# A change to a kernel

A Trainium2 kernel in raw Bass. Each change is traced through the code before it is run; then its result is given, and at the end why.

## The inputs

From the reference program:

~~~python
D_MODEL = 1024
BATCH = 1
SEQ = 1024
DEPTH = 2
GRID_W = 64
CTX_LEN = 256
CONV_W = 3
EPS = 1e-6
SC_CH = 512
FT_CH = 512
FT_GROUPS = 4
FT_GROUP_CH = FT_CH // FT_GROUPS
EVEN_IN = 3 * SC_CH + FT_CH
EVEN_OUT = SC_CH + FT_CH
ATT_HEADS = 8
ATT_KV_HEADS = 2
ATT_GROUP = ATT_HEADS // ATT_KV_HEADS
HEAD_DIM = 64
ATT_SCALE = HEAD_DIM ** -0.5
WINDOW = 128
BLOCK = 128
ROPE_THETA = 10000.0
ML_HEADS = 4
ML_QK_DIM = 64
ML_V_DIM = 128
ML_CHUNK = 64
ATT_Q = ATT_HEADS * HEAD_DIM
ATT_KV = ATT_KV_HEADS * HEAD_DIM
ML_QK = ML_HEADS * ML_QK_DIM
ML_V = ML_HEADS * ML_V_DIM
ODD_IN = ATT_Q + 2 * ATT_KV + 2 * ML_QK + 2 * ML_V + 4 * ML_HEADS
ODD_OUT = ATT_Q + ML_V
D_FF = 2816
N_EVEN = (DEPTH + 1) // 2
N_ODD = DEPTH // 2
kernel_name = "hybrid_conv_fourier_swa_mlstm_dit"
_drawn_inputs = setup_inputs
def setup_inputs(seed: int = 0) -> dict:
    key = jax.random.key(seed)
    ks = jax.random.split(key, 20)
    nrm = lambda k, shape, scale: jax.random.normal(k, shape, jnp.float32) * scale
    return {
        "x": nrm(ks[0], (BATCH, SEQ, D_MODEL), 1.0),
        "c": nrm(ks[1], (BATCH, D_MODEL), 1.0),
        "ctx": nrm(ks[2], (BATCH, CTX_LEN, D_MODEL), 1.0),
        "c_ctx": nrm(ks[3], (D_MODEL,), 1.0),
        "ada_w": nrm(ks[4], (DEPTH, D_MODEL, 6 * D_MODEL), 0.5 * D_MODEL ** -0.5),
        "ada_b": nrm(ks[5], (DEPTH, 6 * D_MODEL), 0.02),
        "norm_g": 1.0 + nrm(ks[6], (DEPTH, 2, D_MODEL), 0.02),
        "even_w_in": nrm(ks[7], (N_EVEN, D_MODEL, EVEN_IN), D_MODEL ** -0.5),
        "even_conv": nrm(ks[8], (N_EVEN, CONV_W, SC_CH), CONV_W ** -0.5),
        "even_w_out": nrm(ks[9], (N_EVEN, EVEN_OUT, D_MODEL), EVEN_OUT ** -0.5),
        "odd_w_in": nrm(ks[10], (N_ODD, D_MODEL, ODD_IN), D_MODEL ** -0.5),
        "odd_gate_b": jnp.array([0.0, 3.0, 0.0, 3.0], jnp.float32)[None, :, None] + nrm(ks[11], (N_ODD, 4, ML_HEADS), 0.1),
        "odd_q_g": 1.0 + nrm(ks[12], (N_ODD, HEAD_DIM), 0.02),
        "odd_k_g": 1.0 + nrm(ks[13], (N_ODD, HEAD_DIM), 0.02),
        "odd_sink": nrm(ks[14], (N_ODD, ATT_HEADS), 0.5),
        "odd_w_out": nrm(ks[15], (N_ODD, ODD_OUT, D_MODEL), ODD_OUT ** -0.5),
        "ffn_w_up": nrm(ks[16], (DEPTH, D_MODEL, 2 * D_FF), D_MODEL ** -0.5),
        "ffn_conv": nrm(ks[17], (DEPTH, CONV_W, D_FF), CONV_W ** -0.5),
        "ffn_w_down": nrm(ks[18], (DEPTH, D_FF, D_MODEL), D_FF ** -0.5),
    }
def setup_inputs(seed=0):
    import zlib
    import numpy as np
    out = dict(_drawn_inputs(seed))
    spreads = {}
    factors = {'odd_q_g': 8.0, 'odd_k_g': 8.0, 'odd_sink': 8.0}
    for name, (base, spread) in spreads.items():
        noise = np.random.default_rng([zlib.crc32(name.encode()), seed]).standard_normal(out[name].shape)
        drawn = base * np.exp(spread * noise) if base else spread * noise
        out[name] = __import__('jax').numpy.asarray(drawn.astype(out[name].dtype))
    for name, factor in factors.items():
        out[name] = (out[name] * factor).astype(out[name].dtype)
    return out
~~~

## The kernel

This version passes the check below. Parts that the changes do not touch are left out, as marked.

~~~python
import math
from contextlib import ExitStack
import numpy as np
import concourse.bass as bass
from concourse import mybir
F32 = mybir.dt.float32
F32R = mybir.dt.float32r
ALU = mybir.AluOpType
ACT = mybir.ActivationFunctionType
AX = mybir.AxisListType
P = 128
DM, KT = 1024, 8
SEQ, CTX = 1024, 256
TOK = SEQ + CTX
NT = TOK // P
BLOCKS = [(0, 512, 0), (512, 512, 0), (1024, 256, 1)]
# ... lines 17 to 21 left out
def program(nc, a):
    es = ExitStack()
    with es:
        def sb(name, shape, dt=F32, stack=None):
            return (stack or es).enter_context(nc.sbuf_tensor(name, shape, dt))
        def sem(name):
            return es.enter_context(nc.semaphore(name))
# ... lines 29 to 37 left out
        gcol = sb("gcol", [P, 30, 8])
# ... lines 39 to 45 left out
        den = sb("den", [P, 2, 4, 2])
# ... lines 47 to 85 left out
        with so:
# ... lines 87 to 93 left out
            with ExitStack() as s2:
# ... lines 95 to 99 left out
                with ExitStack() as s3:
                    kA = sb("kA", [P, TOK], F32, s3)
                    vAt = sb("vAt", [P, 12, P], F32, s3)
                    G = sb("G", [P, TOK], F32, s3)
# ... lines 104 to 111 left out
                with ExitStack() as s3:
                    C = sb("C", [P, 4, 129], F32, s3)
# ... lines 114 to 116 left out
                    XE = sb("XE", [P, 2, 4, P], F32, s3)
                    WT = sb("WT", [P, 2, 4, P], F32, s3)
# ... lines 119 to 137 left out
            with ExitStack() as s2:
                R_rst = sb("R_rst", [P, TOK], F32, s2)
                R_fl = sb("R_fl", [P, TOK], F32, s2)
                R_b = sb("R_b", [P, TOK], F32, s2)
                R_del = sb("R_del", [P, TOK], F32, s2)
                sb("fill6", [P, 4 * TOK], F32, s2)
                R_a = sb("R_a", [P, TOK], F32, s2)
                R_m = sb("R_m", [P, TOK], F32, s2)
                kMt = sb("kMt", [P, NT, 256], F32, s2)
        hsum = qA[:, :, :].rearrange("p a b -> p (a b)").rearrange("p (c v) -> p c v", c=8)
        COS, SIN = rtab[:, 0:1024], rtab[:, 1024:2048]
        ROT, BD = rtab[:, 2048:2176], rtab[:, 2176:2304]
        PS = es.enter_context(nc.psum_tensor("PS", [P, 8, 512], F32))
# ... lines 151 to 245 left out
        def ffn_loads(sp, F):
# ... lines 247 to 249 left out
            def one(j, n, dst, view):
                sp.wait_ge(s_lo, j - 1)
                slot = (F.sp + n) % 2
                sp.dma_start(dst[slot], view).then_inc(s_stage[slot], 16)
            one(F.job, 0, st3, up_view(0))
            st2 = [stage[:, s, :] for s in range(2)]
            with sp.Fori(0, PAIRS) as i:
                j = i * 6 + (F.job + 1)
                one(j, 1, st3, up_view(i * 256 + DFF))
                one(j + 1, 2, st3, up_view(i * 256 + P))
                one(j + 2, 3, st3, up_view(i * 256 + (DFF + P)))
                one(j + 3, 4, st2, down[bass.ds(i * 256, P), :])
# ... lines 262 to 271 stand in the diff
                for q, (wt, ht) in enumerate(((w_hi, h_hi), (w_hi, h_lo), (w_lo, h_hi))):
                    last = nc.tensor.matmul(PS[:, bank, 0:w], wt[:, wslot, k, :], ht[:, k, c0:c0 + w],
                                            start=(k == 0 and q == 0), stop=(k == KT - 1 and q == 2))
            last.then_inc(s_proj, 1)
# ... lines 276 to 327 left out
        def norm_cols(pe, q, n):
            c0, w, _ = BLOCKS[n]
# ... lines 330 to 365 left out
        def fourier_pe(pe, g, stage):
# ... lines 367 to 374 left out
            if stage < 2:
# ... lines 376 to 378 left out
                for j in range(5):
                    c0 = j * P if j < 4 else (516 if stage == 0 else 512)
                    dst = PS[:, 6, j * P:(j + 1) * P] if j < 4 else PS[:, 7, 0:P]
# ... lines 382 to 404 left out
        DOWN_BANK = (6, 7, 2)
        def ffn_pe(pe, F, ada_from=None):
# ... lines 407 to 417 left out
            def down(i, last=False):
# ... lines 419 to 422 left out
                for o in range(KT):
                    for n in range(nb):
                        c = o * nb + n
                        c0, w, _ = F.blocks[n]
# ... lines 427 to 430 left out
                        for f in range(2):
                            for wt, at_ in ((d_hi, a_hi), (d_hi, a_lo), (d_lo, a_hi)):
                                ins = nc.tensor.matmul(PS[:, DOWN_BANK[n], 0:w], wt[:, f, o * P:(o + 1) * P],
                                                       at_[:, f, c0:c0 + w], start=(mm == 0), stop=(mm == 5))
                                mm += 1
                        ins.then_inc(s_down, 1)
# ... lines 437 to 472 left out
            for c in range(KT * nb):
                n, o = divmod(c, KT)
                c0, w, _ = F.blocks[n]
# ... lines 476 to 479 left out
                for f in range(2):
                    for q, (wt, at_) in enumerate(((d_hi, a_hi), (d_hi, a_lo), (d_lo, a_hi))):
                        ins = nc.tensor.matmul(PS[:, c % 3, 0:w], wt[:, f, o * P:(o + 1) * P],
# ... lines 483 to 494 left out
        def hi_job(act, j, dst, used=None, slot=None, count=None):
# ... lines 496 to 506 left out
        def sq_act(act, q, k, n):
            c0, w, _ = BLOCKS[n]
# ... lines 509 to 568 left out
        def ffn_act(act, F, ada_from=None):
# ... lines 570 to 582 left out
            def gate(i, half, after=None):
                if not (isinstance(i, int) and i * 2 + F.fc0 + half == 0):
                    act.wait_ge(s_fc, i * 2 + (F.fc0 + half))
                for n in range(nb):
                    c0, w, _ = F.blocks[n]
# ... lines 588 to 598 left out
            def a_half(i, half):
                if half == 0 and not isinstance(i, int):
                    act.wait_ge(s_down, i * (KT * nb) + F.down)
                for n in range(nb):
                    c0, w, _ = F.blocks[n]
# ... lines 604 to 646 left out
        def chain(dve, ins):
            vn[0] += 1
            ins.then_inc(s_v, 1)
            dve.wait_ge(s_v, vn[0])
        def lo_job(dve, j, wslot):
            dve.wait_ge(s_hi, j + 1)
            nc.vector.tensor_tensor(w_lo[:, wslot, :, :], st3[j % 2], w_hi[:, wslot, :, :].bitcast(F32),
                                    ALU.subtract).then_inc(s_lo, 1)
        def ada_write(dve, j, slot=None, m=None):
            slot = j % 2 if slot is None else slot
            dve.wait_ge(s_asel, j + 1)
            if isinstance(j, int):
                dst, b = mod[:, j, :], cols[:, j:j + 1]
            else:
                dst, b = mod[:, bass.ds(j, 1), :], cols[:, bass.ds(j, 1)]
# ... lines 662 to 672 left out
        def sum_vec(dve, q, k, n):
            c0, w, _ = BLOCKS[n]
# ... lines 675 to 715 left out
        def fold(dve, u, e, o, half, last=False):
            nc.vector.tensor_copy(e[:, 0:half + 1:half], u[:, 0:half + 1:half])
            nc.vector.tensor_tensor(e[:, 1:half], u[:, 1:half], u[:, 2 * half - 1:half:-1], ALU.add)
            ins = nc.vector.tensor_tensor(o[:, 1:half], u[:, 1:half], u[:, 2 * half - 1:half:-1], ALU.subtract)
# ... lines 720 to 727 left out
        def fourier_vec(dve, g, last):
            y = Y[:, 4 + g, :]
            if not last:
# ... lines 731 to 733 left out
                nc.vector.tensor_tensor(y[:, 1023:512:-1], PS[:, 6, 1:512], QS[:, 1:512], ALU.add).then_inc(s_fy, 1)
# ... lines 735 to 738 left out
            nc.vector.tensor_tensor(y[:, 1279:1152:-1], PS[:, 6, 1:P], QS[:, 513:640], ALU.add).then_inc(s_fy, 1)
# ... lines 740 to 747 left out
        def add_residual(dve, bank, o, c0, w, gate_):
            nc.vector.scalar_tensor_tensor(X[:, o, c0:c0 + w], PS[:, bank, 0:w], gate_, X[:, o, c0:c0 + w],
                                           ALU.mult, ALU.add).then_inc(s_res, 1)
        def ffn_vec(dve, F, ada_from=None):
# ... lines 752 to 763 left out
            def conv(i, half):
# ... lines 765 to 768 left out
                for t_ in range(3):
                    tap = cols[:, bass.ds(f + (taps + FT * t_), 1)]
                    src = fpad[:, t_:t_ + F.cw]
                    if t_ == 0:
                        ins = nc.vector.tensor_scalar(fcv[:, 0:F.cw], src, tap, None, ALU.mult)
                    else:
                        ins = nc.vector.scalar_tensor_tensor(fcv[:, 0:F.cw], src, tap, fcv[:, 0:F.cw], ALU.mult, ALU.add)
                    if t_ < 2:
                        ins.then_inc(s_v, 1)
                        dve.wait_ge(s_v, i * 4 + (F.v0 + 2 * half + t_ + 1))
                    else:
                        ins.then_inc(s_fc, 1)
            def product(i, half):
                dve.wait_ge(s_fs, i * 2 + (F.fc0 + half + 1))
                for n in range(nb):
                    c0, w, _ = F.blocks[n]
# ... lines 785 to 789 left out
                    nc.vector.tensor_tensor(fcv[:, s0:s0 + w], fcv[:, s0:s0 + w], PS[:, 3 + n, 0:w],
                                            ALU.mult).then_inc(s_fp, 1)
            def product_lo(i, half):
                for n in range(nb):
                    c0, w, _ = F.blocks[n]
# ... lines 795 to 859 left out
        NODD = len(odd_tiles)
        J_ODD = J_FFN0 + 6 * PAIRS + 1
        odd_job = [J_ODD + n if n < 2 else J_ODD + n - 1 for n in range(NODD)]
        odd_job[2] = None
        J_OUT1 = J_ODD + NODD - 1
# ... lines 865 to 871 left out
        LAT = BLOCKS[:2]
# ... lines 873 to 908 left out
        s_O = sem("attention_out_ready")
        s_yA = sem("attention_hi")
        s_yV = sem("attention_lo")
        s_att = sem("attention_chain")
# ... lines 913 to 919 stand in the diff
        s_gt = sem("gate_rows_transposed")
        s_gc = sem("gate_columns_copied")
        s_mA = sem("mlstm_scores_ready")
        s_mB = sem("mlstm_exponents_made")
        s_mC = sem("mlstm_exponentiated")
        s_mD = sem("mlstm_weights_made")
        s_mE = sem("mlstm_out_ready")
        s_wv = sem("mlstm_values_weighted")
        s_mF = sem("mlstm_out_read")
        s_fT = sem("mlstm_out_transposed")
        s_fm = sem("mlstm_gated")
        s_fhi = sem("mlstm_mix_hi")
        s_flo = sem("mlstm_mix_lo")
# ... lines 933 to 939 left out
        def achain(act, ins):
            an[0] += 1
            ins.then_inc(s_act, 1)
# ... lines 943 to 947 left out
        def layer1_loads(sp):
# ... lines 949 to 970 left out
            sp.wait_ge(s_yV, 8)
            sp.dma_start(sel[:, :, :], a["row_select"]).then_inc(s_rst, 16)
            sp.dma_start(mm_mask[:, :, :], a["mlstm_masks"]).then_inc(s_rst, 16)
            for o in range(KT):
                if o == 2:
                    sp.wait_ge(s_flo, 8)
# ... lines 977 to 990 left out
        def layer1_pool(gp):
            for n, (dst, src) in enumerate((
# ... lines 993 to 995 left out
                gp.dma_start(dst, src).then_inc(s_small, 16)
# ... lines 997 to 1008 left out
            for u, (src, c0, _, _) in enumerate(rope_units):
                if u >= 2:
                    gp.wait_ge(s_rd, u - 1)
                gp.tensor_tensor(rt[u % 2][:, :], src, COS[:, c0:c0 + 512], ALU.mult).then_inc(s_rc, 1)
# ... lines 1013 to 1021 left out
            def block_copies(b, first):
# ... lines 1023 to 1032 left out
                if not first:
                    gp.wait_ge(s_ex, b * 16)
                gp.tensor_copy(rq_s[:, :, :], rq[:, 0:2, bass.ds(b * 8, 8)]).then_inc(s_slr, 1)
                if not first:
                    gp.wait_ge(s_O, b * 4)
                gp.tensor_copy(v_s[:, 0:3, :], vAt[:, bass.ds(b, 3), :]).then_inc(s_slv, 1)
            block_copies(0, True)
            with gp.Fori(1, 8) as b:
                block_copies(b, False)
# ... lines 1042 to 1047 stand in the diff
            for n in range(2, NODD):
                if odd_job[n] is None:
                    pe.wait_ge(s_gll, 1)
                else:
                    pe.wait_ge(s_lo, odd_job[n] + 1)
                for b in range(odd_nb[n]):
                    pe.wait_ge(s_pevA, PEV_ODD + odd_cum[n - 2] + min(b + 1, odd_nb[n - 2]))
                    block_mm(pe, BLOCKS[b], 3 * (n % 2) + b, (n + 1) % 2)
                if pend is not None:
# ... lines 1057 to 1068 left out
                pend = (n, V_TILES.index(n)) if n in V_TILES else None
            rope_pe(pe)
            att_pe(pe, 0, True)
            with pe.Fori(1, 8) as i:
                att_pe(pe, i, False)
            mlstm_pe(pe)
            for o in range(KT):
# ... lines 1076 to 1089 stand in the diff
            ffn_pe(pe, F1)
            for t in range(8):
                for half in range(2):
                    g = 2 * t + half
# ... lines 1094 to 1102 left out
        V_TILES = [n for n, (k, _) in enumerate(odd_tiles) if k in ("va", "vm")]
# ... lines 1104 to 1120 left out
        def rope_pe(pe):
# ... lines 1122 to 1124 left out
            for u, (src, c0, _, t) in enumerate(rope_units):
# ... lines 1126 to 1131 left out
                nc.tensor.matmul(PS[:, u % 2, :], ROT if t is None else rotg[:, :], src, start=True, stop=True).then_inc(s_ro, 1)
# ... lines 1133 to 1139 left out
        def att_pe(pe, i, first):
# ... lines 1141 to 1153 left out
            def outputs(g):
# ... lines 1155 to 1157 left out
                if g == 0:
                    pe.wait_ge(s_slv, i + 1)
                    if not first:
                        pe.wait_ge(s_yV, i)
# ... lines 1162 to 1168 left out
            for u in range(8):
# ... lines 1170 to 1172 left out
                if not (first and u < 2):
                    pe.wait_ge(s_pcA, i * 8 + (u - 1))
                if not (first and u < 1):
                    pe.wait_ge(s_pcV, i * 8 + u)
                for t in range(5):
                    dst = PS[:, 4 + u % 2, t * P:(t + 1) * P] if t < 4 else PS[:, 6, (u % 2) * P:(u % 2 + 1) * P]
                    last = nc.tensor.transpose(dst, pr[:, u % 3, t * P:(t + 1) * P], ident[:, :])
# ... lines 1180 to 1182 left out
            outputs(3)
        m_units = []
        for st_ in range(10):
            m_units.append((0, 8 + st_ if st_ < 2 else st_ - 2, st_ >= 2))
# ... lines 1187 to 1192 stand in the diff
            pe.wait_ge(s_yV, 8)
            for g in range(5):
                if g >= 3:
                    pe.wait_ge(s_gc, g - 2)
# ... lines 1197 to 1201 left out
            srcs = [R_a, R_fl, R_del]
# ... lines 1203 to 1214 left out
            pe.wait_ge(s_zr, 2)
# ... lines 1216 to 1225 left out
            for what, n in order:
                if what == "F":
                    c, at_ = finals[n]
                    pe.wait_ge(s_mF, at_ + 1)
                    if n:
                        pe.wait_ge(s_fm, n)
# ... lines 1232 to 1235 left out
                d, c, _ = m_units[n]
                o = m_out.index(n) if n in m_out else None
                if what == "A":
                    if o:
                        pe.wait_ge(s_mD, 2 * o)
# ... lines 1241 to 1248 left out
                    for h in range(4):
                        last = nc.tensor.matmul(PS[:, 2, h * P:(h + 1) * P], sel[:, 4 * d + h, :], R_b[:, cs], start=True, stop=True)
                    last.then_inc(s_mA, 1)
                else:
# ... lines 1253 to 1258 stand in the diff
                        pe.wait_ge(s_mF, n - 1)
                        for h in range(4):
                            r0 = 64 * (h % 2)
                            dst = PS[:, nb0 + h % 2, (h // 2) * 129:(h // 2 + 1) * 129]
                            nc.tensor.matmul(dst, WT[:, d, h, :], vMt[:, c, h, :], start=True, stop=False)
                            nc.tensor.matmul(dst, qt[r0:r0 + 64, d, h // 2, :], C[r0:r0 + 64, 2 * d + h // 2, :], start=False, stop=True)
                    for h in range(4):
                        r0 = 64 * (h % 2)
                        last = nc.tensor.matmul(PS[r0:r0 + 64, nb0 + h // 2, 258:387], kMt[:, c, h * 64:h * 64 + 64],
# ... lines 1268 to 1270 left out
            pe.wait_ge(s_mF, MF_END)
            pe.wait_ge(s_fm, 7)
            for h in range(4):
                last = nc.tensor.transpose(PS[:, 7, h * P:(h + 1) * P], hsum[:, c, h * P:(h + 1) * P], ident[:, :])
            last.then_inc(s_fT, 1)
        def layer1_act(act):
# ... lines 1277 to 1279 left out
            for n, (kind, t) in enumerate(odd_tiles):
                if 1 <= n and n + 1 < NODD:
                    used = PR_ODD + (5 if n == 1 else odd_cum[n])
                    if odd_job[n + 1] is None:
                        act.wait_ge(s_gw, 8 * 16)
                        act.wait_ge(s_proj, used)
                        nc.scalar.activation(w_hi[:, n % 2, :, :], gw[:, :, :], ACT.Copy).then_inc(s_ghl, 1)
# ... lines 1287 to 1290 left out
                for b in range(odd_nb[n]):
                    c0, w, _ = BLOCKS[b]
                    if b == 0 and n in (4, 6, 8):
# ... lines 1294 to 1296 left out
                        nc.scalar.activation(kt[:, 0:w_], PS[:, 7, 0:w_], ACT.Sqrt, bias=eps_t[:, 0:1], scale=1.0 / 64).then_inc(s_kr, 1)
# ... lines 1298 to 1311 left out
                    if n in V_TILES and V_TILES.index(n) and b == 0:
                        act.wait_ge(s_vt, 3 * V_TILES.index(n))
                    act.wait_ge(s_proj, PR_ODD + (2 * b + n + 1 if n < 2 else odd_cum[n] + b + 1))
                    src = PS[:, 3 * (n % 2) + b, 0:w]
                    if kind == "g":
                        ins = nc.scalar.activation(G[:, c0:c0 + w], src, ACT.Identity, bias=gate_b[:, 0:1])
                    elif kind == "om":
                        ins = nc.scalar.activation(oM[:, t, c0:c0 + w], src, ACT.Sigmoid)
                    elif kind == "km":
                        ins = nc.scalar.activation(kM[:, t, c0:c0 + w], src, ACT.Copy, scale=0.125)
                    else:
                        dst = {"ka": kA[:, c0:c0 + w], "qa": qA[:, t, c0:c0 + w] if b < 2 else None, "va": vtmp[:, c0:c0 + w],
                               "vm": vtmp[:, c0:c0 + w], "qm": qM[:, t % 2, c0:c0 + w] if b < 2 else None}[kind]
                        ins = nc.scalar.activation(dst, src, ACT.Copy)
                    ins.then_inc(s_pevA, 1)
            act.wait_ge(s_proj, PR_OUT1)
            act.wait_ge(s_pevA, PEV_ODD + odd_cum[-1])
            for u, (src, _, _, t) in enumerate(rope_units[2:]):
# ... lines 1330 to 1333 left out
            nc.scalar.activation(rq[:, 2, :], PS[:, 2, 0:64], ACT.Sqrt, bias=eps_t[:, 0:1], scale=1.0 / 64).then_inc(s_rr, 1)
            att_act(act, 0, True)
            act.wait_ge(s_rd, 10)
            achain(act, nc.scalar.activation(lnr[64:128, :], G[64:128, :], ACT.Abs))
            achain(act, nc.scalar.activation(lnr[64:128, :], lnr[64:128, :], ACT.Exp, scale=-1.0))
            nc.scalar.activation(lnr[64:128, :], lnr[64:128, :], ACT.Ln, bias=ones[64:128, 0:1]).then_inc(s_g1, 1)
            with act.Fori(1, 8) as i:
# ... lines 1341 to 1350 stand in the diff
                    sq_act(act, 3, o, n)
            root_act(act, 3, 0)
            root_act(act, 3, 1)
            h_act(act, 3, 0, {3: lambda: hi_job(act, F1.job + 1, w_hi[:, 1 - F1.ws, :, :], PR_FFN1)})
            h_act(act, 3, 1)
            ffn_act(act, F1)
            for g in range(0, 16, 2):
                act.wait_ge(s_oT, g + 1)
                nc.scalar.activation(out_tm[:, g // 2, 0:512], PS[:, g % 6, :], ACT.Copy).then_inc(s_ocA, 1)
        def out_hi(act, o):
            j = J_OUT1 + o
            act.wait_ge(s_wo[j % 2], 32 * (sum(1 for x in range(o + 1) if (J_OUT1 + x) % 2 == j % 2)))
            hi_job(act, j, w_hi[:, o % 2, :, :], PR_OUT1 - odd_nb[-1] if o == 0 else PR_OUT1 + 2 * (o - 1))
        def att_act(act, i, first):
# ... lines 1365 to 1373 left out
            for u in range(8):
                act.wait_ge(s_pt, i * 8 + (u + 1))
                g = u // 2
                if not (first and g < 2):
                    act.wait_ge(s_O, i * 4 + (g - 1))
                nc.scalar.activation(pT[:, g % 2, 0:4, (u % 2) * P:(u % 2 + 1) * P],
                                     PS[:, 4 + u % 2, :].rearrange("p (t q) -> p t q", t=4), ACT.Copy).then_inc(s_pcA, 1)
                if u + 2 < 8:
                    exps(u + 2)
        def att_hi(act, i):
            act.wait_ge(s_O, i * 4)
            nc.scalar.activation(h_hi[:, 0:4, bass.ds(i * P - P, P)], PS[:, 7, :].rearrange("p (j q) -> p j q", j=4),
                                 ACT.Copy).then_inc(s_yA, 1)
        def mlstm_act(act):
            act.wait_ge(s_yV, 8)
            for g in range(5):
                act.wait_ge(s_gt, g + 1)
                for q in range(4):
# ... lines 1392 to 1401 stand in the diff
                if g < 4:
                    cnt = 8 if g < 3 else 6
                    src = PS[:, g % 2, 0:cnt * 64].rearrange("p (s d r) -> p s d r", s=cnt, d=2)[:, :, :, 0:4]
                    nc.scalar.activation(gcol[:, 8 * g:8 * g + cnt, :].rearrange("p s (d r) -> p s d r", d=2), src,
                                         ACT.Copy).then_inc(s_gc, 1)
                else:
                    nc.scalar.activation(dec_bc[:, :, :], PS[:, 2, 0:40].rearrange("p (d c) -> p d c", d=4), ACT.Copy).then_inc(s_gc, 1)
            act.wait_ge(s_gc, 10)
            def values(n):
                d, c, _ = m_units[n]
                if n >= 2:
                    act.wait_ge(s_mE, n - 1)
                for h in range(4):
                    nc.scalar.activation(wv[:, d, h, :], vMt[:, c, h, :], ACT.Copy,
                                         scale=gcol[:, 10 + c, 4 * d + h:4 * d + h + 1]).then_inc(s_wv, 1)
            act.wait_ge(s_ones, 5)
            def final_hi(i):
                c = finals[i][0]
                act.wait_ge(s_fm, i + 1)
                nc.scalar.activation(h_hi[:, 4:8, c * P:(c + 1) * P], gated(c), ACT.Copy).then_inc(s_fhi, 1)
            for n in range(len(m_units) + 1):
                for i, (_, at_) in enumerate(finals):
                    if at_ + 3 == n:
                        final_hi(i)
                if n < len(m_units):
                    d, c, out = m_units[n]
                    values(n)
                    if out:
# ... lines 1430 to 1435 stand in the diff
        def gated(c):
            return hsum[:, c, :].rearrange("p (h t) -> p h t", h=4)
        def layer1_vec(dve):
            for n in range(3):
# ... lines 1440 to 1445 left out
            for n in range(1, NODD):
                if n + 1 < NODD and odd_job[n + 1] is None:
# ... lines 1448 to 1452 left out
                if n in (4, 6, 8):
# ... lines 1454 to 1457 left out
                    nc.vector.scalar_tensor_tensor(kA[:, k0:k0 + w_], kA[:, k0:k0 + w_], head_g[:, 1:2], kt[:, 0:w_],
                                                   ALU.mult, ALU.mult).then_inc(s_kn, 1)
                if n - 1 in V_TILES:
                    q = V_TILES.index(n - 1)
                    for g, (t0, cnt) in enumerate(V_GROUPS):
                        dve.wait_ge(s_vt, 3 * q + g + 1)
                        src = PS[:, 6 + (3 * q + g) % 2, 0:cnt * P].rearrange("p (t c) -> p t c", t=cnt)
                        if q == 0:
                            r0 = (1, 5, 10)[g]
                            dst = vAt[:, r0:r0 + cnt, :]
                        else:
                            dst = vMt[:, t0:t0 + cnt, q - 1, 0:P]
                        nc.vector.tensor_copy(dst, src).then_inc(s_vc, 1)
# ... lines 1471 to 1475 left out
            nc.vector.tensor_scalar(rotg[:, :], ROT, head_g[:, 0:1], None, ALU.mult).then_inc(s_rg, 1)
            chain(dve, nc.vector.tensor_scalar(nsink[:, :], sink[:, :], -1.0, None, ALU.mult))
            for u, (_, c0, dst, t) in enumerate(rope_units):
# ... lines 1479 to 1483 left out
                if t is None:
                    nc.vector.tensor_tensor(dst, rt[u % 2][:, :], rt[2][:, :], ALU.add).then_inc(s_rd, 1)
                else:
                    dve.wait_ge(s_rq, u - 1)
                    nc.vector.scalar_tensor_tensor(dst, rt[u % 2][:, :], head_g[:, 0:1], rt[2][:, :], ALU.mult, ALU.add).then_inc(s_rd, 1)
            dve.wait_ge(s_rr, 1)
            chain(dve, nc.vector.reciprocal(rq[:, 1, :], rq[:, 2, :]))
            nc.vector.tensor_scalar(rq[:, 0, :], rq[:, 1, :], 0.125, None, ALU.mult).then_inc(s_ri, 1)
            dve.wait_ge(s_ri, 1)
            nc.vector.tensor_scalar(rq[:, 1, :], rq[:, 0, :], -1.0, None, ALU.mult).then_inc(s_ri, 1)
            dve.wait_ge(s_amk, 16)
            att_vec(dve, 0, 0, True)
            with dve.Fori(1, 7) as i:
                att_vec(dve, i, 1, False)
            att_vec(dve, 7, 2, False)
# ... lines 1499 to 1508 stand in the diff
                    if o == 0 and n == 0:
                        dve.wait_ge(s_back, 32)
                    dve.wait_ge(s_proj, PR_OUT1 + 2 * o + n + 1)
# ... lines 1512 to 1517 left out
            h_vec(dve, 3, 0, {6: lambda: lo_job(dve, F1.job + 1, 1 - F1.ws)})
# ... lines 1519 to 1523 left out
        def att_vec(dve, i, var, first):
            def top(u):
# ... lines 1526 to 1534 left out
                nc.vector.tensor_tensor_reduce(out=pr[:, u % 3, :].rearrange("p (c k) -> p c k", c=2),
                                               in0=PS[:, 2 * (u % 2):2 * (u % 2) + 2, 0:320],
                                               in1=amask[:, var, :].rearrange("p (c k) -> p c k", c=2),
                                               scale=1.0, scalar=-3.0e38, op0=ALU.add, op1=ALU.max,
                                               accum_out=st8[:, u, 0:1]).then_inc(s_att, 1)
                dve.wait_ge(s_att, i * 24 + att_n(u, 0))
                nc.vector.tensor_scalar(st8[:, u, 1:2], st8[:, u, 0:1], rq_s[:, 1, u:u + 1], nsink[:, u:u + 1],
                                        ALU.mult, ALU.min).then_inc(s_nm, 1)
# ... lines 1543 to 1548 left out
            for u in range(8):
                dve.wait_ge(s_ex, i * 16 + (2 * u + 2))
                nc.vector.tensor_tensor(st8[:, u, 4:5], st8[:, u, 3:4], st8[:, u, 2:3], ALU.add).then_inc(s_att, 1)
                dve.wait_ge(s_att, i * 24 + att_n(u, 1))
                nc.vector.reciprocal(st8[:, u, 5:6], st8[:, u, 4:5]).then_inc(s_att, 1)
                dve.wait_ge(s_att, i * 24 + att_n(u, 2))
                nc.vector.tensor_scalar(pr[:, u % 3, :], pr[:, u % 3, :], st8[:, u, 5:6], None, ALU.mult).then_inc(s_pn, 1)
# ... lines 1556 to 1562 left out
        def att_lo(dve, i):
            dve.wait_ge(s_yA, i)
            nc.vector.tensor_tensor(h_lo[:, 0:4, bass.ds(i * P - P, P)], PS[:, 7, :].rearrange("p (j q) -> p j q", j=4),
                                    h_hi[:, 0:4, bass.ds(i * P - P, P)].bitcast(F32), ALU.subtract).then_inc(s_yV, 1)
        def mlstm_vec(dve):
            v = nc.vector
            fw, bw, rows_ = slice(0, 32), slice(32, 64), slice(0, 64)
# ... lines 1570 to 1572 left out
            chain(dve, v.scalar_tensor_tensor(R_fl[0:64, :], G[64:128, :], 0.0, lnr[64:128, :], ALU.min, ALU.subtract))
            chain(dve, v.tensor_tensor_scan(R_b[fw, :], lnr[fw, :], R_fl[fw, :], 0.0, ALU.mult, ALU.add))
            chain(dve, v.tensor_tensor_scan(R_b[bw, ::-1], lnr[bw, ::-1], R_fl[bw, ::-1], 0.0, ALU.mult, ALU.add))
            chain(dve, v.memset(R_del[0:64, :], 0.0))
            for dst, src in ((R_del[fw, 128:1024:128], R_b[fw, 127:1023:128]), (R_del[fw, 1152:1153], R_b[fw, 1151:1152]),
                             (R_del[fw, 0:1], R_b[fw, 1279:1280]), (R_del[bw, 127:1023:128], R_b[bw, 128:1024:128]),
                             (R_del[bw, 1023:1024], R_b[bw, 1024:1025]), (R_del[bw, 1151:1152], R_b[bw, 1152:1153])):
                chain(dve, v.tensor_copy(dst, src))
            chain(dve, v.tensor_tensor(R_a[rows_, :], G[rows_, :], R_b[rows_, :], ALU.subtract))
# ... lines 1582 to 1588 stand in the diff
                              (m_rows[fw, 0, 9:10], R_m[fw, 1151:1152], R_b[fw, 1151:1152]),
                              (m_rows[bw, 0, 0:7], R_m[bw, 128:1024:128], R_b[bw, 128:1024:128]),
                              (m_rows[bw, 0, 7:9], R_m[bw, 1024:1153:128], R_b[bw, 1024:1153:128])):
                chain(dve, v.tensor_tensor(dst, x, y, ALU.add))
            chain(dve, v.tensor_copy(m_rows[fw, 1, :], R_m[fw, 127:1280:128]))
            chain(dve, v.tensor_copy(m_rows[bw, 1, :], R_m[bw, 0:1280:128]))
            ch = lambda t: t[0:64, :].rearrange("p (c t) -> p c t", t=P)
# ... lines 1596 to 1605 stand in the diff
                dve.wait_ge(s_fT, i + 1)
                v.tensor_tensor(gated(c), PS[:, 7, :].rearrange("p (h t) -> p h t", h=4), oM[:, :, c * P:(c + 1) * P],
                                ALU.mult).then_inc(s_fm, 1)
            for n in range(len(m_units) + 1):
                if n < len(m_units) and m_units[n][2]:
                    d, c, _ = m_units[n]
                    o = m_out.index(n)
                    dve.wait_ge(s_mA, o + 1)
                    if o >= 2:
                        dve.wait_ge(s_mE, n - 1)
                        dve.wait_ge(s_mD, 2 * o - 2)
                    for h in range(4):
                        v.scalar_tensor_tensor(XE[:, d, h, :], PS[:, 2, h * P:(h + 1) * P], gcol[:, c, 4 * d + h:4 * d + h + 1],
                                               mm_mask[:, d, :], ALU.add, ALU.add).then_inc(s_mB, 1)
# ... lines 1620 to 1628 stand in the diff
                    if at_ + 2 == n:
                        gate(i)
            gate(7)
            for i, (c, _) in enumerate(finals):
                dve.wait_ge(s_fhi, i + 1)
                v.tensor_tensor(h_lo[:, 4:8, c * P:(c + 1) * P], gated(c), h_hi[:, 4:8, c * P:(c + 1) * P].bitcast(F32),
                                ALU.subtract).then_inc(s_flo, 1)
        def mlstm_read(dve, n):
            v = nc.vector
            d, c, out = m_units[n]
# ... lines 1639 to 1658 stand in the diff
                    ins = v.tensor_copy(C[:, 2 * d + p2, :], src)
                else:
                    ins = v.scalar_tensor_tensor(C[:, 2 * d + p2, :], C[:, 2 * d + p2, :], dec_bc[:, 2 * d + p2, c:c + 1], src, ALU.mult, ALU.add)
            ins.then_inc(s_mF, 1)
        @block.sync
        def _(sp):
            fc = a["ffn_conv"].rearrange("l w (m p) -> (l w m) p", p=P)
            for dst, src in (
# ... lines 1667 to 1673 left out
            ):
                sp.dma_start(dst, src).then_inc(s_rows, 16)
# ... lines 1676 to 1698 left out
        def _(gp):
            done = 0
            def step(ins):
                nonlocal done
                done += 1
                ins.then_inc(s_const, 1)
# ... lines 1705 to 1725 left out
        def _(pe):
# ... lines 1727 to 1753 left out
            for j in range(2, NEV):
# ... lines 1755 to 1757 left out
                for n in range(3):
# ... lines 1759 to 1766 left out
                    block_mm(pe, BLOCKS[n], 3 * (j % 2) + n, j % 2,
                             hook=(lambda: fourier_pe(pe, j - 2, n)) if j <= 5 else None)
# ... lines 1769 to 1774 left out
            for o in range(KT):
                pe.wait_ge(s_lo, J_OUT0 + o + 1)
                for n in range(3):
# ... lines 1778 to 1782 left out
                    block_mm(pe, BLOCKS[n], 3 * (o % 2) + n, o % 2, KT * n if o == 0 else None, ready_sem=s_mlo)
# ... lines 1784 to 1796 left out
        def _(act):
            act.wait_ge(s_rowT, 1)
            nc.scalar.activation(cols[:, :], PS[:, 7, 0:288], ACT.Copy).then_inc(s_cols, 1)
# ... lines 1800 to 1803 left out
            for g in range(0, 2 * NT, 2):
                act.wait_ge(s_xT, g + 1)
                nc.scalar.activation(X[:, 0:4, (g // 2) * P:(g // 2 + 1) * P],
                                     PS[:, g % 6, :].rearrange("p (k t) -> p k t", k=4), ACT.Copy).then_inc(s_xcA, 1)
            for g in range(6):
# ... lines 1809 to 1812 left out
                if g in (1, 2, 3, 5):
                    m = min(g - 1, 3)
                    act.wait_ge(s_amm, 4 * m + 4)
                    nc.scalar.activation(ada4[:, m, :], PS[:, 3 + m, :], ACT.Copy).then_inc(s_aev, 4)
# ... lines 1817 to 1822 left out
            for j in range(NEV):
# ... lines 1824 to 1831 left out
                for n, (c0, w, _) in enumerate(BLOCKS):
                    bank = 3 * (j % 2) + n
                    if j < 4:
# ... lines 1835 to 1840 left out
                        nc.scalar.activation(U[:, c0:c0 + w], PS[:, bank, 0:w], ACT.Copy).then_inc(s_pevA, 1)
                    elif (j - 4) % 3 == 0:
# ... lines 1843 to 1846 left out
                        nc.scalar.activation(gpad[:, g0:g0 + w], PS[:, bank, 0:w], ACT.Copy).then_inc(s_pevA, 1)
# ... lines 1848 to 1869 left out
        def _(dve):
# ... lines 1871 to 1898 left out
            for j in range(NEV):
# ... lines 1900 to 1912 left out
                for n, (c0, w, _) in enumerate(BLOCKS):
                    bank = 3 * (j % 2) + n
# ... lines 1915 to 2024 left out
~~~

## The check

Each version is built for the chip and then run in the instruction-level simulator with its race detector on. The run must end, and the outputs must be finite and agree with the reference within bounds. A version can fail by a data race, a semaphore race, a deadlock, NaN or inf, wrong values, a read of memory that it has not written, or a refusal by the build. The simulator fills memory that was never written with NaN and refuses most reads of bytes that still belong to an earlier tile. The race detector takes semaphore waits and drains, with what follows from them, as order. Queue order serves between TensorE's matmuls and transposes, except in the row-tile case below; on another engine it does not order a compute instruction's write after an earlier compute instruction's read, whatever the distance. It also counts as data races, when nothing orders them, two engines on one PSUM bank and 32-partition quadrant, reads included; two matmuls from different row tiles of one tiling mode into one bank and quadrant; and two Pool instructions in which different Q7 cores both read or both write the same 16 partitions, the cores being counted from each operand's start partition. A wait on an engine's compute instruction covers its earlier compute instructions. Most reads of SBUF or PSUM bytes last written under another tensor's name are refused, padding included.

## Change 1, to the kernel above

~~~diff
--- before.py
+++ after.py
@@ -262,10 +262,10 @@
                 one(j + 4, 5, st2, down[bass.ds(i * 256 + P, P), :])
                 one(j + 5, 6, st3, up_view(i * 256 + 256))
         CONST = 10
-        def block_mm(pe, blk, bank, wslot, ready=None, hook=None, ready_sem=None):
+        def block_mm(pe, blk, bank, wslot, ready=None, hook=None, ready_sem=None, hook_at=6):
             c0, w, _ = blk
             for k in range(KT):
-                if k == 6 and hook is not None:
+                if k == hook_at and hook is not None:
                     hook()
                 if ready is not None:
                     pe.wait_ge(ready_sem or s_hlo, ready + k + 1)
@@ -913,7 +913,11 @@
         s_tick = sem("attention_scores_waited_for")
         s_rst = sem("row_tables_loaded")
         s_lnr = sem("scan_resets_loaded")
-        s_zr = sem("spare_rows_zeroed")
+        s_zr = sem("rows_zeroed")
+        s_mx = sem("running_maximum_done")
+        s_gxp = sem("minus_m_made")
+        s_mr = sem("mlstm_inverse_ready")
+        s_hs = sem("mlstm_first_sums")
         s_g1 = sem("log_gate_part")
         s_gexp = sem("gate_rows_exponentiated")
         s_gx = sem("gate_exponents_made")
@@ -1042,6 +1046,9 @@
             gp.wait_ge(s_yV, 8)
             gp.memset(R_rst[64:128, :], 0.0).then_inc(s_zr, 1)
             gp.memset(R_b[64:128, :], 0.0).then_inc(s_zr, 1)
+            gp.wait_ge(s_mx, 1)
+            gp.wait_ge(s_zr, 2)
+            gp.tensor_tensor(R_del[0:64, :], R_b[0:64, :], R_m[0:64, :], ALU.add).then_inc(s_gxp, 1)
         def layer1_pe(pe):
             first_pair(pe, 2, ((s_lo, J_ODD + 1), (s_lo, J_ODD + 2)), (1, 0), ((s_res, RES_FFN0), (s_fp, 6 * PAIRS)))
             pend = (1, 0)
@@ -1076,14 +1083,11 @@
                 pe.wait_ge(s_lo, J_OUT1 + o + 1)
                 for n in range(2):
                     if o < 2:
-                        pe.wait_ge(s_fm, 8)
                         pe.wait_ge(s_mF, MF_END)
                     else:
                         pe.wait_ge(s_res, RES_FFN0 + 2 * (o - 2) + n + 1)
-                    if o == 0 and n == 0:
-                        pe.wait_ge(s_yV, 8)
-                        pe.wait_ge(s_flo, 8)
-                    block_mm(pe, LAT[n], 3 * (o % 2) + n, o % 2)
+                    block_mm(pe, LAT[n], 3 * (o % 2) + n, o % 2, hook_at=4,
+                             hook=(lambda: pe.wait_ge(s_flo, 8)) if o == n == 0 else None)
             norm_cols(pe, 3, 0)
             norm_bcast(pe, 3, 0)
             norm_cols(pe, 3, 1)
@@ -1187,6 +1191,7 @@
             m_units.append((1, 9 - st_, st_ >= 2))
         m_out = [n for n, u in enumerate(m_units) if u[2]]
         MF_END = len(m_units)
+        m_first = [n for n in m_out if n < max(x for x in m_out if m_units[x][1] == m_units[n][1])]
         finals = sorted(((c, max(n for n, u in enumerate(m_units) if u[2] and u[1] == c)) for c in range(8)),
                         key=lambda f: f[1])
         def mlstm_pe(pe):
@@ -1253,6 +1258,8 @@
                     nb0 = 3 + 2 * d
                     if n >= 2:
                         pe.wait_ge(s_mF, n - 1)
+                        if n - 2 in m_first:
+                            pe.wait_ge(s_hs, m_first.index(n - 2) + 1)
                     pe.wait_ge(s_wv, 4 * (n + 1))
                     if o is not None:
                         pe.wait_ge(s_mD, 2 * o + 2)
@@ -1341,10 +1348,10 @@
                 att_act(act, i, False)
             att_hi(act, 8)
             mlstm_act(act)
-            out_hi(act, 0)
             for o in range(KT):
                 if o + 1 < KT:
-                    out_hi(act, o + 1)
+                    if o:
+                        out_hi(act, o + 1)
                 else:
                     hi_job(act, F1.job, w_hi[:, F1.ws, :, :], PR_OUT1 + 14)
                 for n in range(2):
@@ -1392,10 +1399,12 @@
                     t, c = divmod(4 * g + q, 10)
                     ins = nc.scalar.activation(kMt[:, c, t * P:(t + 1) * P], PS[:, 3 + g % 3, q * P:(q + 1) * P], ACT.Copy)
                 ins.then_inc(s_gc, 1)
+            out_hi(act, 0)
+            out_hi(act, 1)
             for n, (t, sc) in enumerate(((R_rst, 1.0), (R_fl, 1.0), (R_del, -1.0))):
-                act.wait_ge(s_gx, n + 1)
+                act.wait_ge(*((s_gx, n + 1) if n < 2 else (s_gxp, 1)))
                 nc.scalar.activation(t[0:64, :], t[0:64, :], ACT.Exp, scale=sc).then_inc(s_gexp, 1)
-            act.wait_ge(s_gx, 4)
+            act.wait_ge(s_gx, 3)
             nc.scalar.activation(m_rows[:, 2, :], m_rows[:, 2, :], ACT.Exp).then_inc(s_gexp, 1)
             for g in range(5):
                 act.wait_ge(s_gt, g + 6)
@@ -1430,6 +1439,14 @@
                         o = m_out.index(n)
                         act.wait_ge(s_mB, 4 * (o + 1))
                         nc.scalar.activation(XE[:, d, :, :], XE[:, d, :, :], ACT.Exp).then_inc(s_mC, 1)
+                if n - 1 in m_first:
+                    d, c, _ = m_units[n - 1]
+                    act.wait_ge(s_mr, m_out.index(n - 1) + 1)
+                    for h in range(4):
+                        ins = nc.scalar.activation(hsum[:, c, h * P:(h + 1) * P],
+                                                   PS[:, 3 + 2 * d + h % 2, (h // 2) * 129:(h // 2) * 129 + P],
+                                                   ACT.Copy, scale=den[:, d, h, 1:2])
+                    ins.then_inc(s_hs, 1)
             for i, (_, at_) in enumerate(finals):
                 if at_ + 3 > len(m_units):
                     final_hi(i)
@@ -1499,10 +1516,9 @@
             att_lo(dve, 8)
             mlstm_vec(dve)
             for o in range(KT):
-                if o == 0:
-                    lo_job(dve, J_OUT1, 0)
                 if o + 1 < KT:
-                    lo_job(dve, J_OUT1 + o + 1, (o + 1) % 2)
+                    if o:
+                        lo_job(dve, J_OUT1 + o + 1, (o + 1) % 2)
                 else:
                     lo_job(dve, F1.job, F1.ws)
                 for n, (c0, w, v) in enumerate(LAT):
@@ -1582,7 +1598,9 @@
             chain(dve, v.tensor_tensor_scan(R_m[fw, 1024:1280], R_del[fw, 1024:1280], R_a[fw, 1024:1280], 0.0, ALU.add, ALU.max))
             chain(dve, v.tensor_tensor_scan(R_m[fw, 0:1024], R_del[fw, 0:1024], R_a[fw, 0:1024], R_m[fw, 1279:1280], ALU.add, ALU.max))
             chain(dve, v.tensor_tensor_scan(R_m[bw, 1279:1023:-1], R_del[bw, 1279:1023:-1], R_a[bw, 1279:1023:-1], 0.0, ALU.add, ALU.max))
-            chain(dve, v.tensor_tensor_scan(R_m[bw, 1023::-1], R_del[bw, 1023::-1], R_a[bw, 1023::-1], R_m[bw, 1024:1025], ALU.add, ALU.max))
+            v.tensor_tensor_scan(R_m[bw, 1023::-1], R_del[bw, 1023::-1], R_a[bw, 1023::-1], R_m[bw, 1024:1025],
+                                 ALU.add, ALU.max).then_inc(s_mx, 1)
+            dve.wait_ge(s_mx, 1)
             chain(dve, v.memset(m_rows[:, :, :], 0.0))
             for dst, x, y in ((m_rows[fw, 0, 1:8], R_m[fw, 127:1023:128], R_b[fw, 127:1023:128]),
                               (m_rows[fw, 0, 0:1], R_m[fw, 1279:1280], R_b[fw, 1279:1280]),
@@ -1596,10 +1614,12 @@
             bc = lambda n: m_rows[:, n, :].rearrange("p (c o) -> p c o", o=1).broadcast_to((64, 10, P))
             v.tensor_tensor(ch(R_rst), bc(0), ch(R_m), ALU.subtract).then_inc(s_gx, 1)
             v.tensor_tensor(ch(R_fl), ch(R_a), bc(1), ALU.subtract).then_inc(s_gx, 1)
-            v.tensor_tensor(R_del[0:64, :], R_b[0:64, :], R_m[0:64, :], ALU.add).then_inc(s_gx, 1)
             v.tensor_tensor(m_rows[:, 2, :], m_rows[:, 0, :], m_rows[:, 1, :], ALU.subtract).then_inc(s_gx, 1)
-            dve.wait_ge(s_gx, 4)
+            dve.wait_ge(s_gx, 3)
+            dve.wait_ge(s_gxp, 1)
             chain(dve, v.tensor_scalar(R_b[0:64, :], R_m[0:64, :], -1.0, None, ALU.mult))
+            lo_job(dve, J_OUT1, 0)
+            lo_job(dve, J_OUT1 + 1, 1)
             dve.wait_ge(s_gc, 10)
             def gate(i):
                 c = finals[i][0]
@@ -1620,9 +1640,9 @@
                     v.tensor_tensor(qt[:, d, :, :], qM[:, :, c * P:(c + 1) * P],
                                     PS[:, 0, 256:512].rearrange("p (a b) -> p a b", a=2), ALU.mult)
                     dve.wait_ge(s_mC, o + 1)
-                    for e in range(2):
-                        v.tensor_tensor(WT[:, d, e::2, :], XE[:, d, e::2, :],
-                                        PS[:, e, 0:256].rearrange("p (a b) -> p a b", a=2), ALU.mult).then_inc(s_mD, 1)
+                    v.tensor_tensor(WT[:, d, :, :].rearrange("p (a e) t -> p e a t", e=2),
+                                    XE[:, d, :, :].rearrange("p (a e) t -> p e a t", e=2),
+                                    PS[:, 0:2, 0:256].rearrange("p e (a b) -> p e a b", a=2), ALU.mult).then_inc(s_mD, 2)
                 if n >= 1:
                     mlstm_read(dve, n - 1)
                 for i, (_, at_) in enumerate(finals):
@@ -1639,20 +1659,22 @@
             nb0 = 3 + 2 * d
             dve.wait_ge(s_mE, n + 1)
             if out:
-                for e in range(2):
-                    dn = PS[:, nb0 + e, 128:258:129]
-                    chain(dve, v.tensor_tensor(den[:, d, e::2, 0], dn, gcol[:, 20 + c, 4 * d + e:4 * d + 4:2], ALU.max))
-                    chain(dve, v.scalar_tensor_tensor(den[:, d, e::2, 0], dn, -1.0, den[:, d, e::2, 0], ALU.mult, ALU.max))
-                chain(dve, v.reciprocal(den[:, d, :, 1], den[:, d, :, 0]))
-                first = (c < 4) == (d == 0)
-                for h in range(4):
-                    src = PS[:, nb0 + h % 2, (h // 2) * 129:(h // 2) * 129 + P]
-                    dst = hsum[:, c, h * P:(h + 1) * P]
-                    if first:
-                        ins = v.tensor_scalar(dst, src, den[:, d, h, 1:2], None, ALU.mult)
-                    else:
-                        ins = v.scalar_tensor_tensor(dst, src, den[:, d, h, 1:2], dst, ALU.mult, ALU.add)
-                chain(dve, ins)
+                dn = PS[:, nb0:nb0 + 2, 128:258:129]
+                dst = den[:, d, :, 0].rearrange("p (a e) -> p e a", e=2)
+                gm = gcol[:, 20 + c, 4 * d:4 * d + 4].rearrange("p (a e) -> p e a", e=2)
+                if n - 2 in m_first:
+                    dve.wait_ge(s_hs, m_first.index(n - 2) + 1)
+                chain(dve, v.tensor_tensor(dst, dn, gm, ALU.max))
+                chain(dve, v.scalar_tensor_tensor(dst, dn, -1.0, dst, ALU.mult, ALU.max))
+                v.reciprocal(den[:, d, :, 1], den[:, d, :, 0]).then_inc(s_mr, 1)
+                if n not in m_first:
+                    dve.wait_ge(s_mr, m_out.index(n) + 1)
+                    other = next(x for x in m_first if m_units[x][1] == c)
+                    dve.wait_ge(s_hs, m_first.index(other) + 1)
+                    for h in range(4):
+                        dst = hsum[:, c, h * P:(h + 1) * P]
+                        v.scalar_tensor_tensor(dst, PS[:, nb0 + h % 2, (h // 2) * 129:(h // 2) * 129 + P], den[:, d, h, 1:2],
+                                               dst, ALU.mult, ALU.add)
             for p2 in range(2):
                 src = PS[:, nb0 + p2, 258:387]
                 if n < 2:
~~~

### Trace

1. Hunks in order.
- `block_mm`: new argument `hook_at`, default 6.
- Semaphores: `s_mx`, `s_gxp`, `s_mr`, `s_hs` added.
- Pool: new `tensor_tensor` into `R_del[0:64]` from `R_b`, `R_m`, after `s_mx>=1`, `s_zr>=2`; increments `s_gxp`.
- PE output projection: waits on `s_fm>=8`, `s_yV>=8` dropped; `s_flo>=8` moved into a hook at k=4 of o=0, n=0.
- `m_first` defined; PE "E" step waits on `s_hs`.
- ACT: `out_hi(0)`, `out_hi(1)` moved into `mlstm_act`; gate waits renumbered; new PSUM-to-`hsum` copies (banks 3..6) after `s_mr`, incrementing `s_hs`.
- DVE: `lo_job` for `J_OUT1`, `J_OUT1+1` moved into `mlstm_vec`; last scan increments `s_mx`; `R_del` add removed; `WT` product merged, `s_mD` by 2; `mlstm_read` rewritten.

2. Unit tables. n=2·st+d. For d=0, chunk c=st−2 sits at n=2c+4; for d=1, c=9−st sits at n=19−2c. `m_out`=4..19. The first unit of a chunk is the smaller: c=0..3 give 4, 6, 8, 10 (d=0); c=4..7 give 11, 9, 7, 5 (d=1). `m_first`=[4,...,11], agreeing with the old `(c < 4) == (d == 0)`. `s_hs` reaches 8, `s_mr` 16.

3. Pool add. It overwrites `R_del`, read by the four scans; three are chained and the last increments `s_mx`, so the wait covers them. `R_b[0:64]` and `R_m` are written by DVE before `s_mx`. The memsets of partitions 64..127 are waited on by `s_zr>=2` before the new Pool instruction. All three operands start at partition 0, so each core keeps its own 16 partitions, all in SBUF. DVE overwrites `R_b[0:64]` only after `dve.wait_ge(s_gxp, 1)`; ACT's Exp on `R_del` waits on `s_gxp`. `s_gx` now counts 3 and both waits use 3. No gap here.

4. `out_hi` moved early. `out_hi(0)` waits on `s_wo`, and its `used` count `PR_OUT1 - odd_nb[-1]` is long met; `out_hi(1)` uses `PR_OUT1`, already waited on. The sync queue issues these loads after `s_yV>=8` and waits on `s_flo>=8` only at o==2, so loads 0 and 1 do not depend on the mLSTM. DVE's `lo_job` waits on `s_hi`, which ACT gives before its `s_gx` waits; ACT waits on nothing that DVE issues after `lo_job`. The body of `hi_job` and the load destinations are left out. No cycle shows.

5. Dropped PE waits. `mlstm_pe` ends with `pe.wait_ge(s_fm, 7)` and the last transposes into bank 7. The projection writes banks 0, 1, 3, 4, not bank 7, so `s_fm>=8` guarded no bank it uses beyond what the kept `s_mF>=MF_END` covers. For k<4 the operands `h_hi[:, 0:4]`, `h_lo[:, 0:4]` are covered by `pe.wait_ge(s_yV, 8)` in `mlstm_pe`. For k≥4 the hook waits `s_flo>=8`, and DVE waited on `s_fhi` before each increment. Banks 0..2 were last read by DVE before `s_mF` reached 20; ACT's last bank read (unit 11) is covered by PE's `s_hs>=8` at n=13. The lambda is called at once, so binding is sound.

6. Merged operands. `PS[:, 0:2, 0:256]` as p,e,a,b has three free dims; `WT` head index h=2a+e matches the old `e::2`. `dn` is [p, e, a] at columns 128, 257, matching `dst` and `gm`. One PSUM input each. `s_mD` still rises by 2 per unit; the printed waits 2o, 2o+2, 2o−2 are even. Values agree with the old loop.

7. Deadlock test. ACT iteration n: `values(n)`, wait `s_mB`, Exp, then wait `s_mr` for unit n−1. DVE iteration n: increments `s_mB`, waits `s_mC`, writes `WT`, then `mlstm_read(n-1)`, which waits `s_hs` for unit n−3, given in ACT iteration n−2. PE's E(n−1) needs `s_wv` from `values(n-1)` and `s_hs` of n−3, both earlier. For n=12, `other`=11 (c=4): DVE waits `s_hs>=8`, given in ACT iteration 12 after `s_mr>=8` from `mlstm_read(11)`. No cycle.

8. Does ACT share a PSUM bank with DVE? Take unit n=4, d=0, `nb0`=3. DVE runs `v.reciprocal(...).then_inc(s_mr, 1)`; since 4 is in `m_first`, the block with waits is skipped and DVE goes straight to `for p2 in range(2): src = PS[:, nb0 + p2, 258:387]`, reading banks 3 and 4 on all 128 partitions for the `C` update, with no wait in between. ACT meanwhile passes `act.wait_ge(s_mr, 1)` and reads `PS[:, 3 + 2*d + h % 2, ...]`, banks 3 and 4, columns 0..127 and 129..256, all partitions. ACT's only order with DVE is the reciprocal, which precedes the `C` update; ACT never waits on `s_mF` for unit 4 first. DVE waits on `s_hs>=1` only at `mlstm_read(6)`, after the update. The lines between the hunk's end and `tensor_copy(C...)` are all printed and hold no wait. So the two engines' reads of banks 3 and 4 are unordered in either direction. The Trainium skill, "PSUM — Partial Sum Buffer", states that a ScalarE read and a VectorE read of one bank and quadrant collide even on disjoint columns, and the check counts this as a data race, reads included. The same holds for units 5..11 (banks 5, 6 for d=1). This is a missing order on every schedule.

9. Could an indirect wait close it? ACT's waits in iteration 5 before the copy: `s_mE>=4`, `s_mB>=8`. `s_mB` increments come from DVE iteration 5 before `mlstm_read(4)`. `s_mE>=4` is PE's E(3), earlier than the read of unit 4. Neither follows the `C` update of unit 4, so the race stands.

10. Remaining places. `den[:, d, :, 1]`: ACT's scale read for unit n is before DVE's rewrite at n+2 through `s_hs`. `den[:, d, :, 0]` rewrite at n+2 follows the reciprocal of n: for first units through `s_hs`, otherwise through `s_mr`. `hsum` aliases `qA`, last read in attention, before `s_yV>=8`, which ACT waited on. The accumulation into `hsum` is no longer chained, but the later `s_mF` increment covers it for PE's transposes. PE's rewrite of the banks at n+2 waits on both `s_mF` and `s_hs`.

11. Weighing. Steps 3 to 7 and 10 close. Step 8 leaves ACT's scaled copy and DVE's `C` update on the same banks with no order, first at unit 4, banks 3 and 4. The operands are legal as printed, so the build is expected to succeed, and the forecast is a PSUM bank conflict reported as a data race.

Verdict before the run: it fails with a data race (chance of passing: 5 in 100).

### Result

The version failed with a data race.

~~~text
PsumBankConflict: PSUM bank conflict (core 0): Activation READ(PS) and the earlier DVE READ(PS) both use PSUM bank 3, partitions 0-31, and nothing orders them: the earlier instruction is DVE instruction #1670 and engine Activation is only synchronized with DVE instructions through #1669.
Prior Instruction I-11982 : DVE TensorScalarPtr out=[dt.float32@C_set:[[516, 128], [1, 129]]] in=[dt.float32@C_set:[[516, 128], [1, 129]], dt.float32@dec_bc_set:[[40, 128], [1, 1]], dt.float32@PS_set+1794:[[4096, 128], [1, 129]]] op0=AluOpType.mult reverse0=False op1=AluOpType.add reverse1=False apply_transpose=False is_tensor_scalar_addr=False is_scalar_tensor_tensor=True is_tensor_tensor_scan=False negate_second_output=False 
Current Instruction I-9402 : ACT Activation wait:S[mlstm_inverse_ready]>=1 out=[dt.float32@qA_set:[[4096, 128], [1, 128]]] in=[dt.float32@PS_set+1536:[[4096, 128], [1, 128]], 0, dt.float32@den_set+1:[[16, 128], [1, 1]], 0] func=ActivationFunctionType.Copy 
~~~

## Trying a fix

Step 8 found it. The earlier read at `PS_set+1794` is unit 4's `C` update, column 258 of bank 3; the Activation at `PS_set+1536` passes on `s_mr>=1`, the reciprocal, #1669, which leaves #1670 uncovered. Waiting for unit n-1's `s_mF`, count n, covers the reciprocal and both `C` updates.

~~~diff
--- before.py
+++ after.py
@@ -1442,5 +1442,5 @@
                 if n - 1 in m_first:
                     d, c, _ = m_units[n - 1]
-                    act.wait_ge(s_mr, m_out.index(n - 1) + 1)
+                    act.wait_ge(s_mF, n)
                     for h in range(4):
                         ins = nc.scalar.activation(hsum[:, c, h * P:(h + 1) * P],
~~~

`mlstm_read(n - 1)` raises `s_mF` to n after its last bank read, and DVE's next read of those banks follows unit n+1's `s_hs` wait. That increment waits only for `s_hs` of unit n-3, so no cycle appears for units 4 to 11. PE still waits for both readers. The main risk is a second fault that this one hid, in the later first sums or the early output weights, whose load and slot lines are partly left out. Chance of passing: 86 in 100.

The patched version passed the check.

The run confirms that nothing else in the change fails the check; the patched version was not run on a chip. The patch cures the fault. It gives up any overlap of ACT's copy with the same unit's `C` update. The forecast's "waits only for `s_hs` of unit n-3" is false: `mlstm_read(n - 1)` also does `dve.wait_ge(s_mE, n + 1)`, there with n-1 for n, so `s_mE>=n`.

## Why change 1 failed

The deciding rule stands in the check and in the message: two engines on one bank and 32-partition quadrant race, reads included. The Trainium skill, "PSUM — Partial Sum Buffer", agrees, and reports that a ScalarE read colliding with a VectorE read raises `PSUM_COLLISION` and mostly returns wrong data; the same harm is to be expected on a chip where the reads overlap in time (not run). In the kernel before the change DVE alone read these banks for both purposes.

The trace in hindsight. The forecast was right, and steps 8 and 9 decided it. Step 4's "ACT waits on nothing that DVE issues after `lo_job`" is too wide: it holds for ACT's waits up to `out_hi(1)`, which is all that its deadlock argument needs, but ACT later waits on `s_mB`, `s_mr` and `s_fm`, which DVE gives after `lo_job`. Step 4 rested on the left-out body of `hi_job` and the left-out load destinations; step 7 rested partly on the left-out PE `order`. The patched version differs only in that ACT waits on `s_mF` in place of `s_mr`, and it passed, which settles those doubts, the merged operands of step 6 and the dropped waits of step 5 for the build and simulator, not for the chip.

To carry over. When a PSUM read moves from DVE to ACT, list every DVE read of the same bank and 32-partition quadrant that follows the instruction ACT waits on. Each must be ordered one way: ACT's wait covers it, or it waits for ACT's read, as DVE's next read of these banks does through `s_hs`. This holds even where the columns are disjoint and both only read.
